# A change to a kernel

A Trainium2 kernel in raw Bass for eight cores. Each change is traced through the code before it is run; then its result is given, and at the end why.

## The reference

~~~python
import jax, jax.numpy as jnp
from jax import lax
import numpy as np
D_MODEL = 2048
BATCH = 1
SEQ = 8192
DEPTH = 1
EPS = 1e-6
MEM_LEN = 256
CHUNK = 128
A_GROUP_DIM = 128
A_GROUPS = D_MODEL // A_GROUP_DIM
A_WIDTH = A_GROUPS * A_GROUP_DIM
QK_NOPE = 128
QK_ROPE = 64
V_DIM = 128
MLA_HEADS = D_MODEL // V_DIM
Q_LORA = 512
KV_LORA = 512
MLA_WIDTH = MLA_HEADS * V_DIM
QK_DIM = QK_NOPE + QK_ROPE
ROPE_THETA = 10000.0
Q_BLOCK = 128
MEM_HEADS = 4
MEM_HEAD_DIM = D_MODEL // MEM_HEADS
MEM_WIDTH = MEM_HEADS * MEM_HEAD_DIM
N_BRANCH = 3
BRANCH_WIDTH = D_MODEL
IN_SIZES = (A_WIDTH, A_WIDTH, A_WIDTH,
            Q_LORA, KV_LORA, QK_ROPE, MLA_WIDTH,
            MEM_WIDTH, MEM_WIDTH)
IN_TOTAL = int(sum(IN_SIZES))
IN_SPLITS = [int(o) for o in np.cumsum(IN_SIZES)[:-1]]
kernel_name = "hybrid_gmlp_mla_memory_gated"
def rmsnorm(x, g):
    xf = x.astype(jnp.float32)
    xf = xf * lax.rsqrt(jnp.mean(xf * xf, axis=-1, keepdims=True) + EPS)
    return xf.astype(x.dtype) * g
def layernorm(x, g, b):
    xf = x.astype(jnp.float32)
    mu = jnp.mean(xf, axis=-1, keepdims=True)
    var = jnp.mean(jnp.square(xf - mu), axis=-1, keepdims=True)
    return ((xf - mu) * lax.rsqrt(var + EPS)).astype(x.dtype) * g + b
def rope_tables(positions):
    inv_freq = 1.0 / (ROPE_THETA ** (jnp.arange(0, QK_ROPE, 2, dtype=jnp.float32) / QK_ROPE))
    ang = positions.astype(jnp.float32)[..., None] * inv_freq
    return jnp.cos(ang), jnp.sin(ang)
def apply_rope(t, cos, sin):
    t1, t2 = jnp.split(t, 2, axis=-1)
    cos = cos.astype(t.dtype)
    sin = sin.astype(t.dtype)
    return jnp.concatenate([t1 * cos - t2 * sin, t2 * cos + t1 * sin], axis=-1)
def chunked_spatial_gating(u_raw, v_raw, ln_g, ln_b, w_s, b_s):
    B, S, _ = u_raw.shape
    u = jax.nn.gelu(u_raw)
    v = layernorm(jax.nn.gelu(v_raw), ln_g, ln_b)
    vc = v.reshape(B, S // CHUNK, CHUNK, A_GROUPS, A_GROUP_DIM)
    causal = jnp.tril(jnp.ones((CHUNK, CHUNK), dtype=w_s.dtype))
    ws = w_s * causal[None]
    sv = jnp.einsum('gts,bcsgd->bctgd', ws, vc) + b_s.T[None, None, :, :, None]
    return u * sv.reshape(B, S, A_WIDTH)
def latent_attention(c_q, c_kv, k_rope, cos, sin, q_norm_g, w_uq, kv_norm_g, w_ukv):
    B, S, _ = c_q.shape
    q = (rmsnorm(c_q, q_norm_g) @ w_uq).reshape(B, S, MLA_HEADS, QK_DIM)
    q_nope, q_pe = jnp.split(q, [QK_NOPE], axis=-1)
    q_pe = apply_rope(q_pe, cos[:, :, None, :], sin[:, :, None, :])
    q = jnp.concatenate([q_nope, q_pe], axis=-1)
    kv = (rmsnorm(c_kv, kv_norm_g) @ w_ukv).reshape(B, S, MLA_HEADS, QK_NOPE + V_DIM)
    k_nope, v = jnp.split(kv, [QK_NOPE], axis=-1)
    k_pe = apply_rope(k_rope, cos, sin)
    k_pe = jnp.broadcast_to(k_pe[:, :, None, :], (B, S, MLA_HEADS, QK_ROPE))
    k = jnp.concatenate([k_nope, k_pe], axis=-1)
    qh = q.transpose(0, 2, 1, 3)
    kh = k.transpose(0, 2, 1, 3)
    vh = v.transpose(0, 2, 1, 3)
    n_blk = S // Q_BLOCK
    q_blocks = qh.reshape(B, MLA_HEADS, n_blk, Q_BLOCK, QK_DIM).transpose(2, 0, 1, 3, 4)
    scale = QK_DIM ** -0.5
    key_pos = jnp.arange(S)
    def one_block(args):
        qi, bi = args
        s = jnp.einsum('bhqd,bhkd->bhqk', qi, kh).astype(jnp.float32) * scale
        q_pos = bi * Q_BLOCK + jnp.arange(Q_BLOCK)
        mask = key_pos[None, :] <= q_pos[:, None]
        s = jnp.where(mask[None, None], s, -1e30)
        p = jax.nn.softmax(s, axis=-1).astype(vh.dtype)
        return jnp.einsum('bhqk,bhkd->bhqd', p, vh)
    o = lax.map(one_block, (q_blocks, jnp.arange(n_blk)))
    return o.transpose(1, 0, 3, 2, 4).reshape(B, S, MLA_WIDTH)
def memory_attention(q_m, mem, mem_norm_g, w_mem_kv):
    B, S, _ = q_m.shape
    kv = rmsnorm(mem, mem_norm_g) @ w_mem_kv
    k_m, v_m = jnp.split(kv.reshape(B, MEM_LEN, 2, MEM_HEADS, MEM_HEAD_DIM), 2, axis=2)
    k_m, v_m = k_m[:, :, 0], v_m[:, :, 0]
    q = q_m.reshape(B, S, MEM_HEADS, MEM_HEAD_DIM)
    s = jnp.einsum('bshd,bmhd->bhsm', q, k_m).astype(jnp.float32) * (MEM_HEAD_DIM ** -0.5)
    p = jax.nn.softmax(s, axis=-1).astype(v_m.dtype)
    return jnp.einsum('bhsm,bmhd->bshd', p, v_m).reshape(B, S, MEM_WIDTH)
def hybrid_layer(x, mem, cos, sin, g_pre, w_in, a_ln_g, a_ln_b, a_w_s, a_b_s,
                 q_norm_g, w_uq, kv_norm_g, w_ukv, mem_norm_g, w_mem_kv,
                 w_gate, b_gate, w_branch, w_out, g_post):
    B, S, D = x.shape
    h = rmsnorm(x, g_pre)
    proj = h @ w_in
    u, v, z_a, c_q, c_kv, k_rope, z_b, q_m, z_m = jnp.split(proj, IN_SPLITS, axis=-1)
    y_a = chunked_spatial_gating(u, v, a_ln_g, a_ln_b, a_w_s, a_b_s) * jax.nn.silu(z_a)
    y_b = latent_attention(c_q, c_kv, k_rope, cos, sin, q_norm_g, w_uq, kv_norm_g, w_ukv) * jax.nn.silu(z_b)
    y_m = memory_attention(q_m, mem, mem_norm_g, w_mem_kv) * jax.nn.silu(z_m)
    y = jnp.stack([y_a, y_b, y_m], axis=2)
    p = jnp.einsum('bsnc,ncd->bsnd', y, w_branch)
    gates = jax.nn.sigmoid(h @ w_gate + b_gate).reshape(B, S, N_BRANCH, D)
    merged = jnp.sum(gates * p, axis=2)
    out = merged @ w_out
    return x + rmsnorm(out, g_post)
def setup_inputs(seed: int = 0) -> dict:
    key = jax.random.key(seed)
    ks = jax.random.split(key, 24)
    f32 = jnp.float32
    L, D = DEPTH, D_MODEL
    def w(k, shape, fan_in):
        return jax.random.normal(k, shape, f32) * (fan_in ** -0.5)
    def gain(k, shape):
        return 1.0 + 0.02 * jax.random.normal(k, shape, f32)
    def bias(k, shape):
        return 0.01 * jax.random.normal(k, shape, f32)
    return {
        "x": jax.random.normal(ks[0], (BATCH, SEQ, D), f32),
        "mem": jax.random.normal(ks[1], (BATCH, MEM_LEN, D), f32),
        "positions": jnp.broadcast_to(jnp.arange(SEQ, dtype=jnp.int32)[None], (BATCH, SEQ)),
        "g_pre": gain(ks[2], (L, D)),
        "w_in": w(ks[3], (L, D, IN_TOTAL), D),
        "a_ln_g": gain(ks[4], (L, A_WIDTH)),
        "a_ln_b": bias(ks[5], (L, A_WIDTH)),
        "a_w_s": w(ks[6], (L, A_GROUPS, CHUNK, CHUNK), CHUNK),
        "a_b_s": gain(ks[7], (L, A_GROUPS, CHUNK)),
        "q_norm_g": gain(ks[8], (L, Q_LORA)),
        "w_uq": w(ks[9], (L, Q_LORA, MLA_HEADS * QK_DIM), Q_LORA),
        "kv_norm_g": gain(ks[10], (L, KV_LORA)),
        "w_ukv": w(ks[11], (L, KV_LORA, MLA_HEADS * (QK_NOPE + V_DIM)), KV_LORA),
        "mem_norm_g": gain(ks[12], (L, D)),
        "w_mem_kv": w(ks[13], (L, D, 2 * MEM_WIDTH), D),
        "w_gate": w(ks[14], (L, D, N_BRANCH * D), D),
        "b_gate": bias(ks[15], (L, N_BRANCH * D)),
        "w_branch": w(ks[16], (L, N_BRANCH, BRANCH_WIDTH, D), BRANCH_WIDTH),
        "w_out": w(ks[17], (L, D, D), D),
        "g_post": gain(ks[18], (L, D)),
    }
def reference(x, mem, positions, g_pre, w_in, a_ln_g, a_ln_b, a_w_s, a_b_s,
              q_norm_g, w_uq, kv_norm_g, w_ukv, mem_norm_g, w_mem_kv,
              w_gate, b_gate, w_branch, w_out, g_post):
    cos, sin = rope_tables(positions)
    for l in range(DEPTH):
        x = hybrid_layer(x, mem, cos, sin, g_pre[l], w_in[l], a_ln_g[l], a_ln_b[l],
                         a_w_s[l], a_b_s[l], q_norm_g[l], w_uq[l], kv_norm_g[l], w_ukv[l],
                         mem_norm_g[l], w_mem_kv[l], w_gate[l], b_gate[l], w_branch[l],
                         w_out[l], g_post[l])
    return x
~~~

## The kernel

This version passes the check below. Parts that the changes do not touch are left out, as marked.

~~~python
import numpy as np
import concourse.bass as bass
import concourse.mybir as mybir
from concourse.bass_utils import run_bass_kernel_spmd
F32 = mybir.dt.float32
BF16 = mybir.dt.bfloat16
I32 = mybir.dt.int32
AF = mybir.ActivationFunctionType
ALU = mybir.AluOpType
AX = mybir.AxisListType
P = 128
S = 8192
D = 2048
NCORE = 8
TOK = 1024
EPS = 1e-6
PIECE = 2048
PAGE = 512
TWO_PI = float(2.0 * np.pi)
C1 = 6.28125
C2 = float(2.0 * np.pi - 6.28125)
PC = {}
# ... lines 23 to 26 left out
    PC[_name] = _n
    _n += _cnt
NPIECE = _n
SM_GPRE, SM_QNG, SM_KVG, SM_MEMG, SM_BGATE, SM_CST = 0, 16, 20, 24, 40, 88
SM_IF = 96
SM_N = 128
ROW_LNG, ROW_LNB, ROW_BS, ROW_GPOST = 0, 2048, 4096, 6144
def _fm_pieces(W):
    K, C = W.shape
    kc = K // P
    n = C // P
    t = W.reshape(kc, P, n, P).transpose(2, 1, 0, 3)
    if kc == 16:
        return np.ascontiguousarray(t).reshape(n, P, PIECE)
    raise ValueError
def _tm_pieces(W):
    K, C = W.shape
    g = C // 512
    t = W.reshape(4, 4, P, g, 512).transpose(3, 0, 2, 1, 4)
    return np.ascontiguousarray(t).reshape(g * 4, P, PIECE)
# ... lines 47 to 53 left out
    wu, wv, wza, wcq, wckv, wkr, wzb, wqm, wzm = [w_in[:, o[i]:o[i + 1]] for i in range(9)]
# ... lines 55 to 57 left out
    wcQ = np.ascontiguousarray(wcq.reshape(16, P, 512).transpose(1, 0, 2))
# ... lines 59 to 120 left out
class Sched:
    ENGS = ("pe", "act", "dve", "pool", "sp")
    def __init__(self):
        self.ops = []
        self.where = {}
    def place(self, name, *spans):
        pages = []
        for lo, n in spans:
            pages += [("pg", i) for i in range(lo // PAGE, (lo + n - 1) // PAGE + 1)]
        assert self.where.setdefault(name, tuple(pages)) == tuple(pages)
    def pages(self, names):
        out = {}
        for r in names:
            for q in self.where.get(r, (r,)):
                out[q] = None
        return tuple(out)
    def add(self, eng, fn, reads=(), writes=()):
        op = _Op()
        op.eng, op.fn, op.reads, op.writes = eng, fn, self.pages(reads), self.pages(writes)
        op.dma, op.key, op.ndma = False, None, 0
        op.idx = len(self.ops)
        self.ops.append(op)
        return op
    def dma(self, eng, fn, key, n, reads=(), writes=()):
        op = self.add(eng, fn, reads, writes)
        op.dma, op.key, op.ndma = True, key, n
        return op
# ... lines 148 to 219 left out
        def _(h):
            run("pe", h)
        @block.scalar
        def _(h):
            run("act", h)
        @block.vector
        def _(h):
            run("dve", h)
        @block.gpsimd
        def _(h):
            run("pool", h)
        @block.sync
        def _(h):
            run("sp", h)
def build():
# ... lines 235 to 254 left out
    sb = lambda name, shape, dtype: es.enter_context(nc.sbuf_tensor(name, shape, dtype))
    AR = sb("AR", [P, 205 * 512], BF16)
# ... lines 257 to 261 left out
    ps = es.enter_context(nc.psum_tensor("ps", [P, 8, 512], F32))
    sc = Sched()
    def v2(kb, n, dtype=BF16):
        o = int(kb * 512)
        a = AR[:, o:o + n * (1 if dtype == BF16 else 2)]
        return a if dtype == BF16 else a.bitcast(dtype)
    def v3(kb, a, b, dtype=BF16):
        return v2(kb, a * b, dtype).rearrange("p (a b) -> p a b", a=a)
    def place(name, kb, nkb):
        sc.place(name, (int(kb * 1024), int(nkb * 1024)))
    def pair(b):
        return ps[:, b:b + 2, :].rearrange("p b c -> p (b c)")
    def pregs(b, n=2):
        return tuple("ps%d" % (b + i) for i in range(n))
    def mm32(out_pair_b, w3, act3, h, ks):
        ins = None
        for k in ks:
            for half in range(2):
                ins = h.matmul(ps[:, out_pair_b + half, :], w3[:, k, :], act3(k)[:, half * 512:(half + 1) * 512],
                               start=(k == 0), stop=(k == 15))
        return ins
# ... lines 283 to 286 left out
    def load_piece(idx, dst_ap, region, key):
        def fn(h, sem, idx=idx, dst_ap=dst_ap):
            h.dma_start(out=dst_ap, in_=wts[idx]).then_inc(sem, 16)
        sc.dma("pool", fn, key, 1, writes=(region,))
    class WStream:
        def __init__(self, name, kbs, plist):
            self.name, self.plist = name, plist
            self.bufs = [v2(k, PIECE) for k in kbs]
            for i, k in enumerate(kbs):
                place((name, i), k, 4)
            self.issued = 0
            self.used = 0
        def _issue_upto(self, n):
            while self.issued < min(n, len(self.plist)):
                i = self.issued
                b = i % len(self.bufs)
                load_piece(self.plist[i], self.bufs[b], (self.name, b), "%s%d" % (self.name, b))
                self.issued += 1
        def next(self, held=0):
            i = self.used
            self._issue_upto(i + len(self.bufs) - held)
            self.used += 1
            b = i % len(self.bufs)
            return self.bufs[b], (self.name, b)
        def prefetch(self, n=None):
            self._issue_upto(self.used + (len(self.bufs) if n is None else n))
    cnt_ = {"eb": 0, "sb": 0, "pt": 0, "ob": 0, "mb": 0, "pp": 0, "sg": 0}
    def rot(name, n):
        v = cnt_[name] % n
        cnt_[name] += 1
        return v
# ... lines 318 to 323 left out
    wcq = v3(98, 16, 512)
# ... lines 325 to 344 left out
    CQN = ("cqn",)
# ... lines 346 to 356 left out
    def load_xa(u, parts):
        n, b = ORDER[u], u % 2
        per = 16 // parts
        for q in range(parts):
            def fn(h, sem, q=q):
                h.dma_start(out=v2(114 + 16 * b + 16 // parts * q, 512 * per), in_=xaT[n][:, q * per * 512:(q + 1) * per * 512]).then_inc(sem, 16)
            sc.dma("pool", fn, "xa%d_%d" % (b, q), 1, writes=(("xa", b, q),) if parts == 4 else tuple(("xa", b, r) for r in range(4)))
    ORDER = [1, 3, 0, 2, 5, 4, 7, 6, 9, 8, 11, 10, 13, 12, 15, 14]
    for q in range(4):
        def ld(h, sem, q=q):
            h.dma_start(out=wca[:, 4 * q:4 * q + 4, :], in_=wcA_d[:, 4 * q:4 * q + 4, :]).then_inc(sem, 16)
        sc.dma("pool", ld, "wcA%d" % q, 1, writes=(("wcA", q),))
        def ldx(h, sem, q=q):
            h.dma_start(out=v2(114 + 4 * q, 2048), in_=xaT[ORDER[0]][:, q * 2048:(q + 1) * 2048]).then_inc(sem, 16)
        sc.dma("pool", ldx, "xa0_%d" % q, 1, writes=(("xa", 0, q),))
    sc.dma("pool", lambda h, sem: h.dma_start(out=ident[:], in_=ident_d[:, :]).then_inc(sem, 16), "ident", 1, writes=("ident",))
    load_xa(1, 4)
    sc.dma("pool", lambda h, sem: h.dma_start(out=wcq[:, :, :], in_=wcQ_d[:, :, :]).then_inc(sem, 16), "wcQ", 1, writes=("wcQ",))
    def scale_w(ks, w_, reg):
        for k in ks:
            sc.add("dve", lambda h, k=k: h.tensor_scalar(out=w_[:, k, :], in0=w_[:, k, :], scalar1=small[:, SM_GPRE + k:SM_GPRE + k + 1],
                                                       scalar2=None, op0=ALU.mult), reads=(reg, "small"), writes=(reg,))
# ... lines 379 to 385 left out
        add = lambda *x, **y: ops.append(lambda: sc.add(*x, **y))
# ... lines 387 to 406 left out
    KPE = tuple(("kpe2", n) for n in range(16))
    v16 = lambda ap: ap.rearrange("p (n c) -> p n c", n=16)
    def ang_all(add, a, ra):
        for half in range(2):
            add("dve", lambda h, half=half: h.tensor_copy(out=stat[:, 192:224], in_=posi[:, half * 32:half * 32 + 32]), reads=("posi",), writes=("posf",))
            add("dve", lambda h, half=half: h.tensor_tensor(out=a[:, half * 1024:(half + 1) * 1024].rearrange("p (b f) -> p b f", f=32),
                                               in0=stat[:, 192:224].unsqueeze(2).broadcast_to([P, 32, 32]),
                                               in1=small[:, SM_IF:SM_IF + 32].unsqueeze(1).broadcast_to([P, 32, 32]), op=ALU.mult),
                reads=("posf", "small"), writes=(ra,))
# ... lines 416 to 422 left out
    def ang_own(add, a, ra):
        add("sp_dma", None)
        add("dve", lambda h: h.tensor_scalar(out=a, in0=scr[3][:, 0:1024].bitcast(I32), scalar1=invf, scalar2=None, op0=ALU.mult), reads=(("scr", 3), "small"), writes=(ra,))
# ... lines 426 to 431 left out
    XA = lambda b: tuple(("xa", b, q) for q in range(4))
    scale_cq = [True]
    NQ, NQ_ = 2, 2
# ... lines 435 to 450 left out
            def mm(h):
                ins = None
                for k in range(4 * q, 4 * q + 4):
                    xs = xt[:, k, b * 128:(b + 1) * 128]
                    if is_q:
                        ins = h.matmul(ps[:, bank, :], xs, wcq[:, k, :], start=(k == 0), stop=(k == 15))
                    else:
                        h.matmul(ps[:, bank, :], xs, wca[:, k, 0:512], start=(k == 0), stop=(k == 15))
                        ins = h.matmul(ps[:, kr, b * 64:(b + 1) * 64], xs, wca[:, k, 512:576],
                                       start=(k == 0 and (u >= NQ or b == 0)), stop=(k == 15), skip_group_check=(u < NQ))
                return ins
            sc.add("pe", mm, reads=(("xa", xb_, q), "wcQ" if is_q else ("wcA", q)), writes=pregs(bank, 1) + (() if is_q else pregs(kr, 1)))
        def lat_out(slot, bank):
            sc.add("dve", lambda h: h.tensor_copy(out=craw[:, slot, :], in_=ps[:, bank, :]), reads=pregs(bank, 1), writes=(("craw", slot),))
            sc.add("act", lambda h: h.activation(out=ckvn[:, 0, n * 512:(n + 1) * 512], in_=craw[:, slot, :], func=AF.Square, accum_out=ssq[:, slot:slot + 1]),
                   reads=(("craw", slot),), writes=(jk, sr))
# ... lines 467 to 492 left out
            def mm_bc(h):
                ins = None
                for k in range(16):
                    ins = h.matmul(ps[:, kr, 384:512], ones[:], sq[:, k, 0:128], start=(k == 0), stop=(k == 15))
                return ins
            sc.add("pe", mm_bc, reads=tuple(("sq", q) for q in range(4)) + ("ones",), writes=pregs(kr, 1))
        def mm_ms(h):
            ins = None
            for b in range(4):
                for k in range(16):
                    ins = h.matmul(ps[:, kr, 256 + b:257 + b], sq[:, k, b * 128:(b + 1) * 128], ones[:, 0:1], start=(k == 0), stop=(k == 15))
            return ins
# ... lines 505 to 529 left out
    def tile_tail(u):
# ... lines 531 to 537 left out
            def tr(h, i=i):
                ins = None
                for kk_ in range(2):
                    for b in range(4):
                        ins = h.transpose(tb[i][:, kk_ * 512 + b * 128:kk_ * 512 + (b + 1) * 128], cn[:, b, (2 * i + kk_) * 128:(2 * i + kk_ + 1) * 128], ident[:])
                return ins
            sc.add("pe", tr, reads=tuple(("cn", b) for b in range(4)) + ("ident",), writes=pregs(6 + i, 1))
        def trk(h):
            ins = None
            for b in range(4):
                ins = h.transpose(kt_[:, b * 128:(b + 1) * 128], kro[:, b, :, :].rearrange("p d c -> p (d c)"), ident[:])
            return ins
        sc.add("pe", trk, reads=("kro", "ident"), writes=pregs(kr, 1))
        for kk_ in range(2):
            sc.add("act", lambda h, kk_=kk_: h.activation(out=ckvn[:, kk_, tsl], in_=tb[0][:, kk_ * 512:(kk_ + 1) * 512], func=AF.Copy,
                                                         scale=small[:, SM_KVG + kk_:SM_KVG + kk_ + 1]), reads=pregs(6, 1) + ("small",), writes=(("ckvn", n),))
            sc.add("dve", lambda h, kk_=kk_: h.tensor_scalar(out=ckvn[:, 2 + kk_, tsl], in0=tb[1][:, kk_ * 512:(kk_ + 1) * 512],
                                                            scalar1=small[:, SM_KVG + 2 + kk_:SM_KVG + 3 + kk_], scalar2=None, op0=ALU.mult),
                   reads=pregs(7, 1) + ("small",), writes=(("ckvn", n),))
        sc.add("act", lambda h: h.activation(out=kpe2[:, tsl], in_=kt_[:, 0:512], func=AF.Copy), reads=pregs(kr, 1), writes=(("kpe2", n),))
        if own:
            j = n // 2
            bank = rot("mb", 4)
            qb = ps[:, bank, :].bitcast(BF16)
            def trq(h):
                ins = None
                for k in range(4):
                    ins = h.transpose(qb[:, k * 128:(k + 1) * 128], cn[:, 4, k * 128:(k + 1) * 128], ident[:])
                return ins
# ... lines 567 to 574 left out
        place(("kT", t), 80 + t, 1)
        sc.place(("vaug", t), (96 * 1024 + t * 4 * 258, 4 * 258))
    VAUG = tuple(("vaug", t) for t in range(16))
    yb = v3(113, 16, 1024)
    for h_ in range(16):
        place(("yb", h_), 113 + 2 * h_, 2)
    qn = [v2(145 + 2 * i, 1024) for i in range(2)]
    qr = [v2(149 + 2 * i, 1024) for i in range(2)]
    for i in range(2):
        for hf in range(2):
            place(("qn", i, 512 * hf), 145 + 2 * i + hf, 1)
            place(("qr", i, 512 * hf), 149 + 2 * i + hf, 1)
    pT = [v3(153 + 2 * i, 2, 512) for i in range(4)]
    for i in range(4):
        place(("pT", i), 153 + 2 * i, 2)
    maskb = v3(161, 8, 128)
    place("maskb", 161, 2)
    on = [v3(163 + i, 3, 128) for i in range(2)]
    for i in range(2):
        place(("on", i), 163 + i, 1)
    rcp = [stat[:, 96 + 4 * i:100 + 4 * i] for i in range(2)]
    QSC = float(192.0 ** -0.5)
    NHEAD = 16
    PASSES = ((0, 2), (3, 5), (6, 7))
    wsh = WStream("wh", (189, 193), [PC["head"] + h for h in range(16)])
    def head_weights():
        w, wr = wsh.next()
        return w.rearrange("p (k c) -> p k c", k=4), wr
    def steps_of(hd):
        out = []
        for pi, (ja, jb) in enumerate(PASSES):
            for G in range(jb + 1):
                jl = max(ja, G)
                n = (jb + 1 - jl) * 128
                m = 512 // n
                for p0 in range(0, 4, m):
                    out.append(dict(hd=hd, pi=pi, ja=ja, jb=jb, jl=jl, n=n, G=G, i=len(out),
                                    kes=[G * 8 + 2 * (p0 + q) for q in range(m)], last=False))
            out[-1]["last"] = True
        return out
    def rot(name, n):
        v = cnt_[name] % n
        cnt_[name] += 1
        return v
    def head_weights():
        w, wr = wsh.next()
        return w.rearrange("p (k c) -> p k c", k=4), wr
    def q_units(hd, wh, wr):
        units = []
        for half in range(2):
            hs = slice(half * 512, (half + 1) * 512)
            for kind in range(2):
                st = {}
                def part(ks, kind=kind, hs=hs, st=st):
                    if ks[0] == 0:
                        st["b"] = 4 + rot("eb", 2)
                    b = st["b"]
                    def fn(h, b=b):
                        ins = None
                        for k in ks:
                            ins = h.matmul(ps[:, b, :], wh[:, k, kind * 128:kind * 128 + 128], cqn[:, k, hs], start=(k == 0), stop=(k == 3))
                        return ins
                    sc.add("pe", fn, reads=(wr,) + CQN, writes=pregs(b, 1))
                    if ks[-1] != 3:
                        return
                    if kind == 0:
                        sc.add("dve", lambda h: h.tensor_scalar(out=qn[hd % 2][:, hs], in0=ps[:, b, :], scalar1=QSC, scalar2=None, op0=ALU.mult),
                               reads=pregs(b, 1), writes=(("qn", hd % 2, hs.start),))
                    else:
                        emit_qr(hd, hs, b)
                units.append(lambda part=part: part((0, 1)))
                units.append(lambda part=part: part((2, 3)))
        return units
    def emit_qr(hd, hs, b):
        sc.add("dve", lambda h: h.scalar_tensor_tensor(out=qr[hd % 2][:, hs], in0=ps[:, b, :], scalar=QSC, in1=Tq[:, hs], op0=ALU.mult, op1=ALU.mult),
               reads=pregs(b, 1) + ("Tq0", "Tq1"), writes=(("qr", hd % 2, hs.start),))
    def k_units(t, wh, wr):
        st = {}
        def part(ks):
            if ks[0] == 0:
                st["b"] = 4 + rot("eb", 2)
            b = st["b"]
            def fn(h):
                ins = None
                for k in ks:
                    ins = h.matmul(ps[:, b, :], wh[:, k, 256:384], ckvn[:, k, t * 512:(t + 1) * 512], start=(k == 0), stop=(k == 3))
                return ins
            sc.add("pe", fn, reads=(wr, ("ckvn", t)), writes=pregs(b, 1))
            if ks[-1] == 3:
                sc.add("dve", lambda h: h.tensor_copy(out=kT[:, t * 512:(t + 1) * 512], in_=ps[:, b, :]), reads=pregs(b, 1), writes=(("kT", t),))
        return [lambda: part((0, 1)), lambda: part((2, 3))]
    def v_units(t, wh, wr):
        st = {}
        def part(bis):
# ... lines 669 to 671 left out
            def fn(h):
                ins = None
                for bi in bis:
                    blk = t * 4 + bi
                    for k in range(4):
                        ins = h.matmul(ps[:, b, bi * 128:(bi + 1) * 128], ckvn[:, k, blk * 128:(blk + 1) * 128], wh[:, k, 384:512],
                                       start=(k == 0), stop=(k == 3))
                return ins
# ... lines 680 to 683 left out
        return [lambda: part((0, 1)), lambda: part((2, 3))]
    def tile_units(t, wh, wr):
        return k_units(t, wh, wr) + v_units(t, wh, wr)
    def emit_qk(s):
        sb = 2 * rot("sb", 2)
        s["sb"] = sb
        hd, n, G = s["hd"], s["n"], s["G"]
        c0, c1 = s["jl"] * 128, (s["jb"] + 1) * 128
        masked = G >= s["ja"]
        q_, r_ = qn[hd % 2], qr[hd % 2]
        def fn(h):
            for i, ke in enumerate(s["kes"]):
                for r in range(2):
                    kb = ke + r
                    h.matmul(ps[:, sb + r, i * n:(i + 1) * n], kT[:, kb * 128:(kb + 1) * 128], q_[:, c0:c1],
                             start=(i == 0), stop=False, skip_group_check=True)
            ins = None
            for i, ke in enumerate(s["kes"]):
                for r in range(2):
                    kb = ke + r
                    ins = h.matmul(ps[:, sb + r, i * n:(i + 1) * n], kpe2[:, kb * 128:(kb + 1) * 128],
                                   r_[:, c0:c1], start=False, stop=True, skip_group_check=True)
            return ins
        sc.add("pe", fn, reads=tuple(sorted({("kT", ke // 4) for ke in s["kes"]})) + tuple(sorted({("kpe2", ke // 4) for ke in s["kes"]}))
               + tuple(("qn", hd % 2, o) for o in (0, 512)) + tuple(("qr", hd % 2, o) for o in (0, 512)),
               writes=pregs(sb))
    def emit_exp(s):
        w = s["n"] * len(s["kes"])
        pt = rot("pt", 4)
        s["pt"] = pt
        sb = s["sb"]
        sc.add("act", lambda h: h.activation(out=pT[pt][:, :, 0:w], in_=ps[:, sb:sb + 2, 0:w], func=AF.Exp), reads=pregs(sb), writes=(("pT", pt),))
    def emit_min(s):
        if s["G"] < s["ja"]:
            return
        k0, m, n, pt = s["kes"][0] % 8, len(s["kes"]), s["n"], s["pt"]
        for r in range(2):
            ev = pT[pt][:, r, 0:m * n].rearrange("p (i c) -> p i c", c=n)[:, :, 0:128]
            mv = maskb.rearrange("p (i r) c -> p r i c", r=2)[:, r, k0 // 2:k0 // 2 + m, :]
            sc.add("dve", lambda h, ev=ev, mv=mv: h.tensor_tensor(out=ev, in0=ev, in1=mv, op=ALU.min), reads=(("pT", pt), "maskb"), writes=(("pT", pt),))
    def emit_pv(s):
        if s["i"] in first_of_pass:
            cnt_["cur"] = 6 + rot("ob", 2)
        ob = cnt_["cur"]
        pt, n = s["pt"], s["n"]
        def fn(h):
            ins = None
            for i, ke in enumerate(s["kes"]):
                for r in range(2):
                    kb = ke + r
                    for j in range(s["jl"], s["jb"] + 1):
                        o = (j - s["ja"]) * 129
                        ins = h.matmul(ps[:, ob, o:o + 129], pT[pt][:, r, i * n + (j - s["jl"]) * 128:i * n + (j - s["jl"] + 1) * 128],
                                       vaug[:, kb, :], start=(kb == 0 and j == s["ja"]), stop=(kb == 8 * j + 7), skip_group_check=True)
            return ins
        sc.add("pe", fn, reads=(("pT", pt),) + tuple(sorted({("vaug", ke // 4) for ke in s["kes"]})), writes=pregs(ob, 1))
        return ob
    def emit_final(s, ob):
        hd, ja, nj = s["hd"], s["ja"], s["jb"] + 1 - s["ja"]
        f = ob - 6
        ov = ps[:, ob, 0:nj * 129].rearrange("p (j c) -> p j c", c=129)
        sc.add("dve", lambda h: h.reciprocal(out=rcp[f][:, 0:nj], in_=ov[:, :, 128]), reads=pregs(ob, 1), writes=(("rcp", f),))
        for j in range(nj):
            sc.add("dve", lambda h, j=j: h.tensor_scalar(out=on[f][:, j, :], in0=ov[:, j, 0:128], scalar1=rcp[f][:, j:j + 1], scalar2=None, op0=ALU.mult),
                   reads=pregs(ob, 1) + (("rcp", f),), writes=(("on", f),))
        def tr():
            b = 4 + rot("eb", 2)
            tb = ps[:, b, :].bitcast(BF16)
            def fn(h):
                ins = None
                for j in range(nj):
                    ins = h.transpose(tb[:, j * 128:(j + 1) * 128], on[f][:, j, :], ident[:])
                return ins
            sc.add("pe", fn, reads=(("on", f), "ident"), writes=pregs(b, 1))
            sc.add("dve", lambda h: h.tensor_copy(out=yb[:, hd, ja * 128:(ja + nj) * 128], in_=tb[:, 0:nj * 128]), reads=pregs(b, 1), writes=(("yb", hd),))
        return tr
    for u in range(16):
        if u == 0:
            tile_main(0)
            scale_w(range(16), wcq, "wcQ")
            sc.dma("pool", lambda h, sem: h.dma_start(out=tri[:], in_=tri_d[:, :]).then_inc(sem, 16), "tri", 1, writes=("tri",))
        else:
            tile_main(u)
        if u + 2 < 16:
            load_xa(u + 2, 1)
        if u == 2:
            wsh.prefetch()
        if 1 <= u < 6:
            for op in qops[3 * (u - 1):3 * u]:
                op()
    sc.dma("pool", lambda h, sem: h.dma_start(out=v2(161, 1024), in_=mask_d[:, :]).then_inc(sem, 16), "mask", 1, writes=("maskb",))
    sc.add("dve", lambda h: h.memset(vaug[:, :, 128:129], 1.0), writes=VAUG)
    all_steps = []
    for hd in range(NHEAD):
        all_steps += steps_of(hd)
    per_head = len(all_steps) // NHEAD
    n_c = len([s for s in all_steps[:per_head] if s["pi"] == 2])
    n_ab = per_head - n_c
    first_of_pass = {s["i"] for q, s in enumerate(all_steps[:per_head]) if q == 0 or all_steps[q - 1]["last"]}
    wh0, wr0 = head_weights()
    for t in range(6):
        for u in tile_units(t, wh0, wr0):
            u()
        if t == 1:
            tile_tail(15)
            sc.add("act", lambda h: h.activation(out=rstd_o, in_=rstd_o, func=AF.Sqrt, bias=EPS, scale=1.0 / D), reads=("rstd_o",), writes=("rstd_o",))
    for u in q_units(0, wh0, wr0):
        u()
    rest = []
    for t in range(6, 16):
        rest += tile_units(t, wh0, wr0)
    fill, done, span_ = rest, 0, n_ab
    HT_KB = [165 + 2 * k for k in range(8)] + [2 * k for k in range(8)]
    hT = lambda k: v2(HT_KB[k], 1024)
    for k in range(16):
        place(("hT", k), HT_KB[k], 2)
    HT = tuple(("hT", k) for k in range(16))
    STG_KB = [32 + 4 * i for i in range(8)] + [137, 141]
    stg = [v2(kb, 1024, F32) for kb in STG_KB]
    for i in range(10):
        place(("stg", i), STG_KB[i], 4)
    def load_stg(k):
        i = 8 + k % 2 if k < 8 else k - 8
        sc.dma("sp", lambda h, sem: h.dma_start(out=stg[i], in_=xoT_d[:, k * 1024:(k + 1) * 1024]).then_inc(sem, 16), "stg%d" % i, 1, writes=(("stg", i),))
    def scale_stg(k):
        i = 8 + k % 2 if k < 8 else k - 8
        sc.add("dve", lambda h: h.scalar_tensor_tensor(out=hT(k), in0=stg[i], scalar=small[:, SM_GPRE + k:SM_GPRE + k + 1],
                                                     in1=rstd_o, op0=ALU.mult, op1=ALU.mult), reads=(("stg", i), "rstd_o", "small"), writes=(("hT", k),))
    MSC = float(512.0 ** -0.5)
    pl_z = []
    for c in range(16):
        pl_z.append(PC["zb"] + c)
        if c >= 4 and c < 12:
            pl_z += [PC["memk"] + 2 * (c - 4), PC["memk"] + 2 * (c - 4) + 1]
    pl_z += [q for c in range(16) for q in (PC["zm"] + c, PC["memv"] + c)]
    RING = (181, 185, 16, 20, 24, 28)
    wsz = WStream("wz", RING, pl_z)
    memn = v3(189, 16, 256)
    place("memn", 189, 8)
    msq = v3(64, 16, 256)
    place("msq", 64, 8)
    kmT = v3(72, 16, 256)
    place("kmT", 72, 8)
    vm = v3(80, 2, 2048)
    place("vm", 80, 8)
    Ah = [v3(88 + 8 * i, 16, 256) for i in range(2)]
    for i in range(2):
        for q in range(8):
            place(("Ah", i, q), 88 + 8 * i + q, 1)
    pm = v3(104, 2, 1024)
    for i in range(2):
        place(("pm", i), 104 + 2 * i, 2)
    rs = v2(108, 1024, F32)
    place("rs", 108, 4)
    zt = [v2(145 + 2 * i, 1024) for i in range(2)]
    tmpb = [v2(149 + 2 * i, 1024) for i in range(2)]
    for i in range(2):
        place(("zt", i), 145 + 2 * i, 2)
        place(("tmpb", i), 149 + 2 * i, 2)
    ym = v3(32, 16, 1024)
    for k in range(16):
        place(("ym", k), 32 + 2 * k, 2)
    pend = {}
    emit_qk(all_steps[0])
    emit_exp(all_steps[0])
    for g, s in enumerate(all_steps):
        i, hd = s["i"], s["hd"]
        if i == n_ab and hd + 1 < NHEAD:
            whn, wrn = head_weights()
            fill = q_units(hd + 1, whn, wrn)
            for t in range(6):
                fill += tile_units(t, whn, wrn)
            done, span_, base = 0, n_c, n_ab
        elif i == 0:
            if hd > 0:
                fill = []
                for t in range(6, 16):
                    fill += tile_units(t, whn, wrn)
            done, span_, base = 0, n_ab - 1, 0
        if hd == NHEAD - 1:
            if i == 0:
                wsz.prefetch(2)
            if i == n_ab:
                for k in range(8, 16):
                    load_stg(k)
                wsz.prefetch()
                sc.dma("pool", lambda h, sem: h.dma_start(out=v2(189, 4096), in_=memT[:, :]).then_inc(sem, 16), "memn", 1, writes=("memn",))
            if i >= n_ab + 5 and i - n_ab - 5 < 8:
                scale_stg(8 + i - n_ab - 5)
        if hd == 0 and i >= 4 and i < 12:
            sl = slice((i - 4) * 128, (i - 3) * 128)
            sc.add("dve", lambda h, sl=sl: h.reciprocal(out=rstd_o[:, sl], in_=rstd_o[:, sl]), reads=("rstd_o",), writes=("rstd_o",))
        if 1 <= hd < 9:
            if i == 0:
                load_stg(hd - 1)
            if i == n_ab:
                scale_stg(hd - 1)
        if g + 1 < len(all_steps):
            emit_qk(all_steps[g + 1])
            emit_exp(all_steps[g + 1])
        emit_min(s)
        goal = min(len(fill), -(-len(fill) * (i - base + 1) // span_))
        while done < goal:
            fill[done]()
            done += 1
        if i == per_head - 1:
            fill, done = [], 0
        if g in pend:
            pend.pop(g)()
        for s in ([all_steps[g - 1]] if g else []) + ([s] if g + 1 == len(all_steps) else []):
            ob = emit_pv(s)
            if s["last"]:
                pend[g + 2] = emit_final(s, ob)
    for g in sorted(pend):
        pend[g]()
    def next_pair():
        return 2 * rot("pp", 3)
    def single():
        return 6 + rot("sg", 2)
    def proj(ws, act3, act_regs, parts=(range(16),)):
        w, wr = ws.next()
        w3 = w.rearrange("p (k c) -> p k c", k=16)
        b = next_pair()
        for ks in parts:
            sc.add("pe", lambda h, ks=ks: mm32(b, w3, act3, h, ks), reads=(wr,) + tuple(act_regs[ks.start:ks.stop]), writes=pregs(b))
        return b
    def mem_k(c):
        w, wr = wsz.next()
        w3 = w.rearrange("p (k c) -> p k c", k=16)
        bank = single()
        def mm(h):
            ins = None
            for k in range(16):
                ins = h.matmul(ps[:, bank, 0:256], w3[:, k, :], memn[:, k, :], start=(k == 0), stop=(k == 15))
            return ins
        sc.add("pe", mm, reads=(wr, "memn"), writes=pregs(bank, 1))
        sc.add("act", lambda h: h.activation(out=kmT[:, c, :], in_=ps[:, bank, 0:256], func=AF.Copy), reads=pregs(bank, 1), writes=("kmT",))
    sc.add("dve", lambda h: h.tensor_tensor(out=msq, in0=memn, in1=memn, op=ALU.mult), reads=("memn",), writes=("msq",))
    for c in range(16):
        b = proj(wsz, hT, HT, (range(8), range(8, 12), range(12, 16)) if c == 0 else (range(16),))
        z = zt[c % 2]
        sc.add("act", lambda h, b=b, z=z: h.activation(out=z, in_=pair(b), func=AF.Silu), reads=pregs(b), writes=(("zt", c % 2),))
        sc.add("dve", lambda h, c=c, z=z: h.tensor_tensor(out=yb[:, c, :], in0=yb[:, c, :], in1=z, op=ALU.mult),
               reads=(("yb", c), ("zt", c % 2)), writes=(("yb", c),))
        if c == 0:
            bank = single()
            def mm_ssm(h, bank=bank):
                ins = None
                for k in range(16):
                    ins = h.matmul(ps[:, bank, 0:256], ones[:], msq[:, k, :], start=(k == 0), stop=(k == 15))
                return ins
            sc.add("pe", mm_ssm, reads=("msq", "ones"), writes=pregs(bank, 1))
            mtmp = v2(88, 256, F32)
            mrst = v2(89, 256, F32)
            sc.add("act", lambda h, bank=bank: h.activation(out=mtmp, in_=ps[:, bank, 0:256], func=AF.Sqrt, bias=EPS, scale=1.0 / D),
                   reads=pregs(bank, 1), writes=(("Ah", 0, 0),))
            sc.add("dve", lambda h: h.reciprocal(out=mrst, in_=mtmp), reads=(("Ah", 0, 0),), writes=(("Ah", 0, 1),))
            for k in range(16):
                sc.add("dve", lambda h, k=k: h.scalar_tensor_tensor(out=memn[:, k, :], in0=memn[:, k, :], scalar=small[:, SM_MEMG + k:SM_MEMG + k + 1],
                                                                  in1=mrst, op0=ALU.mult, op1=ALU.mult),
                       reads=("memn", ("Ah", 0, 1), "small"), writes=("memn",))
        if c >= 4 and c < 12:
            mem_k(2 * (c - 4))
            mem_k(2 * (c - 4) + 1)
    QRING = (153, 157, 161, 189, 193, 197)
    vbank = 6
    for c in range(16):
        b = proj(wsz, hT, HT)
        sc.add("act", lambda h, b=b, c=c: h.activation(out=ym[:, c, :], in_=pair(b), func=AF.Silu), reads=pregs(b), writes=(("ym", c),))
        grp, kq = c // 4, c % 4
        w, wr = wsz.next()
        w3 = w.rearrange("p (k c) -> p k c", k=4)
        def mm_vm(h, w3=w3, kq=kq):
            ins = None
            for mb in range(2):
                for kk in range(4):
                    ins = h.matmul(ps[:, 6 + mb, :], memn[:, kq * 4 + kk, mb * 128:(mb + 1) * 128], w3[:, kk, :],
                                   start=(kq == 0 and kk == 0), stop=(kq == 3 and kk == 3))
            return ins
        sc.add("pe", mm_vm, reads=(wr, "memn"), writes=pregs(6, 2))
        if kq == 3:
            for mb in range(2):
                sc.add("dve", lambda h, mb=mb, grp=grp: h.tensor_copy(out=vm[:, mb, grp * 512:(grp + 1) * 512], in_=ps[:, 6 + mb, :]),
                       reads=pregs(6 + mb, 1), writes=("vm",))
    wsq = WStream("wq", (153, 157, 161) + RING[0:6], [PC["qm"] + i for i in range(16)])
    wsq.prefetch()
    def absorb_units(hm):
        pcs = [wsq.next(q) for q in range(4)]
        units = []
        for q in range(8):
            def unit(q=q):
                bank = single()
                def mm(h):
                    ins = None
                    for i2 in range(2):
                        fi = 2 * q + i2
                        for dc in range(4):
                            ins = h.matmul(ps[:, bank, i2 * 256:(i2 + 1) * 256], pcs[dc][0][:, fi * 128:(fi + 1) * 128], kmT[:, hm * 4 + dc, :],
                                           start=(dc == 0), stop=(dc == 3))
                    return ins
                sc.add("pe", mm, reads=tuple(p_[1] for p_ in pcs) + ("kmT",), writes=pregs(bank, 1))
                dst = Ah[hm % 2][:, 2 * q:2 * q + 2, :].rearrange("p a b -> p (a b)")
                if q % 2:
                    sc.add("act", lambda h: h.activation(out=dst, in_=ps[:, bank, :], func=AF.Copy, scale=MSC), reads=pregs(bank, 1), writes=(("Ah", hm % 2, q),))
                else:
                    sc.add("dve", lambda h: h.tensor_scalar(out=dst, in0=ps[:, bank, :], scalar1=MSC, scalar2=None, op0=ALU.mult),
                           reads=pregs(bank, 1), writes=(("Ah", hm % 2, q),))
            units.append(unit)
        return units
    pms = [v3(104, 2, 1024), v3(197, 2, 1024)]
    for i in range(2):
        for mb in range(2):
            place(("pm", i, mb), (104, 197)[i] + 2 * mb, 2)
    def mem_scores(hm):
        A_, pm_ = Ah[hm % 2], pms[hm % 2]
        for mb in range(2):
            b = next_pair()
            def mm_sm(h, mb=mb, b=b):
                ins = None
                for k in range(16):
                    for half in range(2):
                        ins = h.matmul(ps[:, b + half, :], A_[:, k, mb * 128:(mb + 1) * 128], hT(k)[:, half * 512:(half + 1) * 512],
                                       start=(k == 0), stop=(k == 15))
                return ins
            sc.add("pe", mm_sm, reads=tuple(("Ah", hm % 2, q) for q in range(8)) + HT, writes=pregs(b))
            sc.add("act", lambda h, mb=mb, b=b: h.activation(out=pm_[:, mb, :], in_=pair(b), func=AF.Exp), reads=pregs(b), writes=(("pm", hm % 2, mb),))
    def mem_sums(hm, units):
        pm_ = pms[hm % 2]
        b = next_pair()
        def mm_rs(h):
            ins = None
            for half in range(2):
                for mb in range(2):
                    ins = h.matmul(ps[:, b + half, :], ones[:], pm_[:, mb, half * 512:(half + 1) * 512], start=(mb == 0), stop=(mb == 1))
            return ins
        sc.add("pe", mm_rs, reads=(("pm", hm % 2, 0), ("pm", hm % 2, 1), "ones"), writes=pregs(b))
        for q in range(4):
            sl = slice(q * 256, q * 256 + 256)
            sc.add("dve", lambda h, sl=sl: h.reciprocal(out=rs[:, sl], in_=pair(b)[:, sl]), reads=pregs(b), writes=("rs",))
            for un in units[2 * q:2 * q + 2]:
                un()
    def mem_values(hm):
        pm_ = pms[hm % 2]
        for dc in range(4):
            c = hm * 4 + dc
            b = next_pair()
            t_ = tmpb[dc % 2]
            def mm_ym(h, c=c, b=b):
                ins = None
                for half in range(2):
                    for mb in range(2):
                        ins = h.matmul(ps[:, b + half, :], vm[:, mb, c * 128:(c + 1) * 128], pm_[:, mb, half * 512:(half + 1) * 512],
                                       start=(mb == 0), stop=(mb == 1))
                return ins
            sc.add("pe", mm_ym, reads=(("pm", hm % 2, 0), ("pm", hm % 2, 1), "vm"), writes=pregs(b))
            sc.add("dve", lambda h, b=b, t_=t_: h.tensor_tensor(out=t_, in0=pair(b), in1=rs, op=ALU.mult), reads=pregs(b) + ("rs",), writes=(("tmpb", dc % 2),))
            sc.add("dve", lambda h, c=c, t_=t_: h.tensor_tensor(out=ym[:, c, :], in0=ym[:, c, :], in1=t_, op=ALU.mult),
                   reads=(("ym", c), ("tmpb", dc % 2)), writes=(("ym", c),))
    for un in absorb_units(0):
        un()
    mem_scores(0)
    for un in absorb_units(1):
        un()
    for hm in range(4):
        mem_sums(hm, absorb_units(hm + 2) if hm < 2 else [])
        if hm < 3:
            mem_scores(hm + 1)
        mem_values(hm)
    vg = v3(64, 8, 2048)
    for j in range(8):
        for g in range(4):
            place(("vg", j, g), 64 + 4 * j + g, 1)
    YA_KB = (153, 189, 197, 96)
    yag = [v3(k, 4, 1024) for k in YA_KB]
    ya = lambda c: yag[c // 4][:, c % 4, :]
    for c in range(16):
        place(("ya", c), YA_KB[c // 4] + 2 * (c % 4), 2)
    lnt = [v2(104 + 2 * i, 512, F32) for i in range(4)]
    for i in range(4):
        place(("lnt", i), 104 + 2 * i, 2)
    bsb = [v2(161 + 2 * i, 512, F32) for i in range(2)]
# ... lines 1065 to 1071 left out
    mvs = bst[:, 192:208].rearrange("p (j t) -> p j t", t=2)
    pl_a = [PC["v"] + i for i in range(16)] + [PC["u"] + c for c in range(16)] + [PC["za"] + c for c in range(16)]
    wsa = WStream("wa", RING, pl_a)
    wsa.prefetch()
    sc.dma("pool", lambda h, sem: h.dma_start(out=v2(149, 2048), in_=wsT_d[:, :]).then_inc(sem, 16), "wsTb", 1, writes=("wsTb",))
    for grp in range(4):
        for kq in range(4):
            w, wr = wsa.next()
            w3 = w.rearrange("p (k c) -> p k c", k=4)
            for j in range(8):
                def mm_vt(h, w3=w3, kq=kq, j=j):
                    ins = None
                    for kk in range(4):
                        ins = h.matmul(ps[:, j, :], hT(kq * 4 + kk)[:, j * 128:(j + 1) * 128], w3[:, kk, :],
                                       start=(kq == 0 and kk == 0), stop=(kq == 3 and kk == 3))
                    return ins
# ... lines 1088 to 1100 left out
    def ld_row(dst, off, key, region):
        sc.dma("sp", lambda h, sem: h.dma_start(out=dst, in_=rows_d[0:1, off:off + 512].to_broadcast([P, 512])).then_inc(sem, 16), key, 1, writes=(region,))
# ... lines 1103 to 1105 left out
        def ld():
            ld_row(lnt[i], ROW_LNG + 512 * g, "lnt%d" % i, ("lnt", i))
            ld_row(lnt[i + 1], ROW_LNB + 512 * g, "lnt%d" % (i + 1), ("lnt", i + 1))
        for j in range(8):
            def unit(j=j):
                if j == 0:
                    ld()
                vs = vg[:, j, g * 512:(g + 1) * 512]
                sc.add("dve", lambda h: h.scalar_tensor_tensor(out=vs, in0=vs, scalar=mvs[:, j, 0:1], in1=lnt[i], op0=ALU.subtract, op1=ALU.mult),
                       reads=(("vg", j, g), "bst", ("lnt", i)), writes=(("vg", j, g),))
                sc.add("dve", lambda h: h.scalar_tensor_tensor(out=vs, in0=vs, scalar=mvs[:, j, 1:2], in1=lnt[i + 1], op0=ALU.mult, op1=ALU.add),
                       reads=(("vg", j, g), "bst", ("lnt", i + 1)), writes=(("vg", j, g),))
# ... lines 1118 to 1131 left out
            def mm(h):
                ins = None
                for gi in range(4):
                    g = gq * 4 + gi
                    ins = h.matmul(ps[:, bank, gi * 128:(gi + 1) * 128], vg[:, j, g * 128:(g + 1) * 128], wsTb[:, g, :], start=True, stop=True)
                return ins
# ... lines 1138 to 1167 left out
    NORD = (1, 2, 0)
# ... lines 1169 to 1175 left out
    for c in range(16):
        for q, n in enumerate(NORD):
# ... lines 1178 to 1191 left out
            b2 = next_pair()
            def mm_b(h, b2=b2, w3=w3, yfn=yfn):
                ins = None
                for k in range(16):
                    for half in range(2):
                        ins = h.matmul(ps[:, b2 + half, :], w3[:, k, :], yfn(k)[:, half * 512:(half + 1) * 512], start=(k == 0), stop=(k == 15))
                return ins
# ... lines 1199 to 1212 left out
    WO_KB = [0, 4, 8, 12, 165, 169, 173, 177]
# ... lines 1214 to 1219 left out
    NY = 4
    XO_KB = (121, 129, 189, 197)
    YO_KB = (137, 96, 104, 145)
# ... lines 1223 to 1236 left out
    MG = tuple(("mg", c) for c in range(16))
    def load_xob(j):
        sc.dma("sp", lambda h, sem: h.dma_start(out=xob[j % NY], in_=xo_d[j * 128:(j + 1) * 128, :]).then_inc(sem, 16),
               "xob%d" % (j % NY), 1, writes=(("xob", j % NY),))
    def out_mm(j, grp, bank):
        def mm(h):
            ins = None
            for k in range(16):
                ins = h.matmul(ps[:, bank, :], mg(k)[:, j * 128:(j + 1) * 128], wop[grp * 4 + k // 4][0].rearrange("p (k c) -> p k c", k=4)[:, k % 4, :],
                               start=(k == 0), stop=(k == 15))
            return ins
        sc.add("pe", mm, reads=MG + tuple(wop[grp * 4 + q][1] for q in range(4)), writes=pregs(bank, 1))
# ... lines 1249 to 1251 left out
    for grp in range(2):
# ... lines 1253 to 1288 left out
    for i, s in enumerate(sem_names):
        sems[s] = es.enter_context(nc.semaphore("s%d" % i))
# ... lines 1291 to 1295 left out
def kernel(**inputs):
    per_core = prep_inputs(inputs)
    nc = build()
    in_maps = [d for _, d in per_core]
    res = run_bass_kernel_spmd(nc, in_maps, core_ids=list(range(NCORE)))
    out = np.zeros((1, S, D), np.float32)
    for (idx, _), r in zip(per_core, res.results):
        out[0, idx] = r["y"]
    return out
~~~

## The check

Each version is built for the chip and then run in the instruction-level simulator with its race detector on. The run must end, and the outputs must be finite and agree with the reference within bounds. A version can fail by a data race, a semaphore race, a deadlock, NaN or inf, wrong values, a read of memory that it has not written, or a refusal by the build. The simulator fills memory that was never written with NaN and refuses most reads of bytes that still belong to an earlier tile. The race detector takes semaphore waits and drains, with what follows from them, as order. Queue order serves between TensorE's matmuls and transposes, except in the row-tile case below; on another engine it does not order a compute instruction's write after an earlier compute instruction's read, whatever the distance. It also counts as data races, when nothing orders them, two engines on one PSUM bank and 32-partition quadrant, reads included; two matmuls from different row tiles of one tiling mode into one bank and quadrant; and two Pool instructions in which different Q7 cores both read or both write the same 16 partitions, the cores being counted from each operand's start partition. A wait on an engine's compute instruction covers its earlier compute instructions. Most reads of SBUF or PSUM bytes last written under another tensor's name are refused, padding included.

## Change 1, to the kernel above

~~~diff
--- before.py
+++ after.py
@@ -587,6 +587,8 @@
     pT = [v3(153 + 2 * i, 2, 512) for i in range(4)]
     for i in range(4):
         place(("pT", i), 153 + 2 * i, 2)
+    rt1 = v2(143, 512, F32)
+    place("rt1", 143, 2)
     maskb = v3(161, 8, 128)
     place("maskb", 161, 2)
     on = [v3(163 + i, 3, 128) for i in range(2)]
@@ -747,7 +749,7 @@
             sc.add("dve", lambda h, j=j: h.tensor_scalar(out=on[f][:, j, :], in0=ov[:, j, 0:128], scalar1=rcp[f][:, j:j + 1], scalar2=None, op0=ALU.mult),
                    reads=pregs(ob, 1) + (("rcp", f),), writes=(("on", f),))
         def tr():
-            b = 4 + rot("eb", 2)
+            b = ob
             tb = ps[:, b, :].bitcast(BF16)
             def fn(h):
                 ins = None
@@ -760,12 +762,13 @@
     for u in range(16):
         if u == 0:
             tile_main(0)
-            scale_w(range(16), wcq, "wcQ")
             sc.dma("pool", lambda h, sem: h.dma_start(out=tri[:], in_=tri_d[:, :]).then_inc(sem, 16), "tri", 1, writes=("tri",))
         else:
             tile_main(u)
         if u + 2 < 16:
             load_xa(u + 2, 1)
+        if u == 1:
+            scale_w(range(16), wcq, "wcQ")
         if u == 2:
             wsh.prefetch()
         if 1 <= u < 6:
@@ -815,9 +818,11 @@
         pl_z.append(PC["zb"] + c)
         if c >= 4 and c < 12:
             pl_z += [PC["memk"] + 2 * (c - 4), PC["memk"] + 2 * (c - 4) + 1]
-    pl_z += [q for c in range(16) for q in (PC["zm"] + c, PC["memv"] + c)]
+    for i in range(8):
+        pl_z += [PC["zm"] + i, PC["memv"] + 2 * i, PC["memv"] + 2 * i + 1]
+    pl_z += [PC["qm"] + i for i in range(16)] + [PC["zm"] + 8 + i for i in range(8)]
     RING = (181, 185, 16, 20, 24, 28)
-    wsz = WStream("wz", RING, pl_z)
+    wsz = WStream("wz", RING + (153, 157, 161), pl_z)
     memn = v3(189, 16, 256)
     place("memn", 189, 8)
     msq = v3(64, 16, 256)
@@ -843,6 +848,12 @@
     ym = v3(32, 16, 1024)
     for k in range(16):
         place(("ym", k), 32 + 2 * k, 2)
+    def mixed(hd, wh, wr):
+        a = q_units(hd, wh, wr)
+        out = []
+        for t in range(6):
+            out += tile_units(t, wh, wr) + a[2 * t:2 * t + 2]
+        return out
     pend = {}
     emit_qk(all_steps[0])
     emit_exp(all_steps[0])
@@ -850,9 +861,7 @@
         i, hd = s["i"], s["hd"]
         if i == n_ab and hd + 1 < NHEAD:
             whn, wrn = head_weights()
-            fill = q_units(hd + 1, whn, wrn)
-            for t in range(6):
-                fill += tile_units(t, whn, wrn)
+            fill = mixed(hd + 1, whn, wrn)
             done, span_, base = 0, n_c, n_ab
         elif i == 0:
             if hd > 0:
@@ -866,7 +875,7 @@
             if i == n_ab:
                 for k in range(8, 16):
                     load_stg(k)
-                wsz.prefetch()
+                wsz.prefetch(6)
                 sc.dma("pool", lambda h, sem: h.dma_start(out=v2(189, 4096), in_=memT[:, :]).then_inc(sem, 16), "memn", 1, writes=("memn",))
             if i >= n_ab + 5 and i - n_ab - 5 < 8:
                 scale_stg(8 + i - n_ab - 5)
@@ -947,13 +956,14 @@
             mem_k(2 * (c - 4) + 1)
     QRING = (153, 157, 161, 189, 193, 197)
     vbank = 6
-    for c in range(16):
+    def gate_m(c):
         b = proj(wsz, hT, HT)
-        sc.add("act", lambda h, b=b, c=c: h.activation(out=ym[:, c, :], in_=pair(b), func=AF.Silu), reads=pregs(b), writes=(("ym", c),))
+        sc.add("act", lambda h: h.activation(out=ym[:, c, :], in_=pair(b), func=AF.Silu), reads=pregs(b), writes=(("ym", c),))
+    def mem_v(c):
         grp, kq = c // 4, c % 4
         w, wr = wsz.next()
         w3 = w.rearrange("p (k c) -> p k c", k=4)
-        def mm_vm(h, w3=w3, kq=kq):
+        def mm_vm(h):
             ins = None
             for mb in range(2):
                 for kk in range(4):
@@ -963,10 +973,13 @@
         sc.add("pe", mm_vm, reads=(wr, "memn"), writes=pregs(6, 2))
         if kq == 3:
             for mb in range(2):
-                sc.add("dve", lambda h, mb=mb, grp=grp: h.tensor_copy(out=vm[:, mb, grp * 512:(grp + 1) * 512], in_=ps[:, 6 + mb, :]),
+                sc.add("dve", lambda h, mb=mb: h.tensor_copy(out=vm[:, mb, grp * 512:(grp + 1) * 512], in_=ps[:, 6 + mb, :]),
                        reads=pregs(6 + mb, 1), writes=("vm",))
-    wsq = WStream("wq", (153, 157, 161) + RING[0:6], [PC["qm"] + i for i in range(16)])
-    wsq.prefetch()
+    for c in range(8):
+        mem_v(2 * c)
+        gate_m(c)
+        mem_v(2 * c + 1)
+    wsq = wsz
     def absorb_units(hm):
         pcs = [wsq.next(q) for q in range(4)]
         units = []
@@ -1046,6 +1059,9 @@
         un()
     for hm in range(4):
         mem_sums(hm, absorb_units(hm + 2) if hm < 2 else [])
+        if hm >= 2:
+            for c in range(4 * hm, 4 * hm + 4):
+                gate_m(c)
         if hm < 3:
             mem_scores(hm + 1)
         mem_values(hm)
~~~

### Trace

1. The hunks in order.
 - `rt1` at KB 143 to 145, a name and a page placement.
 - `tr()` takes PSUM bank `ob` (6 or 7) instead of a bank from `eb` (4 or 5).
 - `scale_w` on `wcq` moves from after tile u=0 to after tile u=1.
 - `pl_z` gets a new tail, and `wsz` gets nine slots, adding KB 153, 157 and 161.
 - `mixed()` interleaves the next head's Q units with its tile units and replaces the old `fill`.
 - `wsz.prefetch()` becomes `prefetch(6)`.
 - The zm/memv loop is split into `gate_m` and `mem_v`, called in a new order. `wsq = wsz`.
 - `gate_m(8..15)` moves into the `hm >= 2` trips.

2. `rt1`: does any operation use it? No printed line reads or writes the view, and `place` only records pages. It overlaps `("stg", 9)` at 141 to 145, but a placement without an access adds no operation. Closed.

3. `b = ob` in `tr`: could bank `ob` already hold a newer pass? The pass lengths from `steps_of` are as follows. Pass 0 has 4+2+1=7 steps. Pass 1 has 16+2+1=19. Pass 2 has 14+1=15. The total is 41, so n_c=15 and n_ab=26. If the last PV is emitted in trip g, `pend[g + 2]` runs two trips later, while the other bank of 6/7 is accumulating. Bank `ob` returns at least 7 trips later, and its first matmul has `start=True`. The DVE reads of `ov` carry `pregs(ob, 1)`, and the transposes write the same region, so they are ordered after those reads. The output is 384 bf16 columns (768 B), inside the bank. The copy out reads `pregs(b, 1)`. It holds.

4. `scale_w` moved: does a Q matmul read `wcq` before it is scaled? `ORDER` is [1, 3, 0, 2, ...] and own tiles use `j = n // 2`. The exact `is_q` condition is in `tile_main`, which is left out. With own tiles being the even ones, the first is u=2, and the scale is emitted in trip u=1. Nothing printed contradicts this. The region "wcQ" keeps reads and writes tied either way.

5. The nine-slot ring: do slots 6 to 8 destroy `pT`, `maskb` or `on`? `prefetch(2)` issues pieces 0 and 1. `prefetch(6)` at i == n_ab issues up to 6, slots 0 to 5 only. The first `wsz.next()` comes in `proj` after the step loop and issues up to 9, slots 6, 7 and 8. These cover KB 153 to 165, after every `emit_pv` and the remaining `pend` have been emitted. `place((self.name, i), k, 4)` gives these slots the same pages as `pT`, `maskb` and `on`, so the DMAs have tracked predecessors. Slot 8 ends at 165, where `hT` 0 begins. No overlap.

6. Holding four pieces in `absorb_units`: `wsq.next(q)` issues up to i+9-q, so the highest index is i+8-q. The oldest held piece is i-q, whose slot is reused only by i-q+9. That one is not issued. The units passed to `mem_sums` are emitted before the following `gate_m` calls `next`. No held piece is overwritten.

7. The order of pieces against calls: does each `next()` get the piece its caller means? The printed list tail is
 `pl_z += [PC["zm"] + i, PC["memv"] + 2 * i, PC["memv"] + 2 * i + 1]`.
 The calls are `mem_v(2 * c)`, `gate_m(c)`, `mem_v(2 * c + 1)`. The first part of the list has 16 zb and 16 memk pieces, so index 32 begins the tail, and the c loop consumes exactly 32.
 - c=0: index 32 is zm+0, taken by `mem_v(0)`. Index 33 is memv+0, taken by `gate_m(0)`. Index 34 is memv+1, taken by `mem_v(1)`, which is right.
 - c=3: index 41 is zm+3 to `mem_v(6)`, 42 is memv+6 to `gate_m(3)`, and 43 is memv+7 to `mem_v(7)`.
 - c=7: index 53 is zm+7 to `mem_v(14)`, 54 is memv+14 to `gate_m(7)`, and 55 is memv+15 to `mem_v(15)`.
 The count is right (24 pieces), but the roles are swapped. `WStream.next` looks only at `self.used` and does not reorder. Therefore `vm` is formed with gate weights for every even K quarter in every column group, and `ym` for c 0 to 7 is the Silu of a product with memory value weights in another layout. The data is finite.

8. Does anything later correct it? `vm` is written only by the copy in `mem_v`, and `ym` 0 to 7 is then multiplied by the attention result in `mem_values`. The memory branch is wrong over all heads, and half its gates are wrong. The sizes are of order one, so this does not round away.

9. The rest of the list: pieces 56 to 71 are qm 0 to 15, taken by four `absorb_units`. Then zm+8 to zm+15 are taken by `gate_m(8..11)` at hm=2 and `gate_m(12..15)` at hm=3. Each comes before `mem_values(hm)` reads the same `ym`. These agree.

10. PSUM in this part: `mem_v` accumulates in banks 6 and 7 over four calls. `gate_m` uses `next_pair`, banks 0 to 5. No `single()` falls between the kq calls, so no start flag clears an open group.

11. `mixed`: is the list still complete? `q_units` returns 8 entries, consumed by t=0..3, so the total is 24+8=32. At trip 14 of pass 2 the goal is ceil(32·14/15)=30. The Q units end at index 23, before the next head's first `emit_qk`.

12. But does tile 0 get overwritten too early? Units 0 to 3 are K and V of tile 0. The goal is 3 after the first trip (i=26) and 5 after the second (i=27). The step at i=26 has kes [0, 2], blocks 0 to 3, `("vaug", 0)`. Its QK was emitted in trip 25, so kT is safe. Its PV is emitted at the end of trip 27, since the loop emits `all_steps[g - 1]` after the fill. Unit 3, the second half of V for tile 0, runs in the fill of trip 27, before that PV. The copy into `vaug` is in the left-out lines of `v_units`. If it is with the last part, PV of blocks 0 to 3 for queries j=6, 7 uses the next head's values. Before the change this unit had index 11 and came in the sixth trip of the pass. The tracked order then fixes the wrong sequence without a race. For tile 1, unit 9 comes in the fifth trip and its PV in the third, so only tile 0 is touched.

13. Forecast: two faults, both giving finite wrong numbers. The piece order of step 7 is certain from printed lines. The `vaug` order of step 12 depends on unseen lines but gives the same kind of failure. Page tracking leaves no unordered access, the waits stay satisfiable, and no operand becomes illegal. The run should end and the comparison with the reference should fail.

Verdict before the run: it gives wrong values (chance of passing: 2 in 100).

### Result

The version gave wrong values.

~~~text
output 0 (1, 8192, 2048): relative error 1.144e-01 (under 2e-2 is asked for); farthest at (0, 6541, 1322): -0.38823944330215454 for -1.5543155670166016
~~~

## Trying a fix

Steps 7 and 12 found the faults that likely make up the relative error 1.144e-01: swapped zm and memv pieces in `pl_z`, and `mixed` emitting tile 0's V units before the old head's last PV. At (0, 6541, 1322) the value is -0.388 instead of -1.554.

~~~diff
--- before.py
+++ after.py
@@ -820,5 +820,5 @@
             pl_z += [PC["memk"] + 2 * (c - 4), PC["memk"] + 2 * (c - 4) + 1]
     for i in range(8):
-        pl_z += [PC["zm"] + i, PC["memv"] + 2 * i, PC["memv"] + 2 * i + 1]
+        pl_z += [PC["memv"] + 2 * i, PC["zm"] + i, PC["memv"] + 2 * i + 1]
     pl_z += [PC["qm"] + i for i in range(16)] + [PC["zm"] + 8 + i for i in range(8)]
     RING = (181, 185, 16, 20, 24, 28)
@@ -851,7 +851,7 @@
     def mixed(hd, wh, wr):
         a = q_units(hd, wh, wr)
-        out = []
+        out = a[:4]
         for t in range(6):
-            out += tile_units(t, wh, wr) + a[2 * t:2 * t + 2]
+            out += tile_units(t, wh, wr) + a[2 * t + 4:2 * t + 6]
         return out
     pend = {}
~~~

The list now follows the calls: memv, zm, memv. With four Q units first, tile 0's V units have indices 6 and 7. The goals are 5 in trip 27 and 7 in trip 28, so both follow the PV at the end of trip 27, whichever unit carries the copy. Later tiles keep more distance, and the count stays 32. The remaining risk is the moved `scale_w`, since the calls that emit its readers stand in left-out lines. Chance of passing: 88 in 100.

The patched version passed the check.

The run confirms that the two hunks together cure the failure; it was not run on a chip. The piece hunk mends printed lines. The `mixed` hunk was never tested alone. It is needed only if left-out lines of `v_units` emit the copy into `vaug` with the V units themselves, which no printed line shows. It gives up part of the interleave: four Q units lead. In "before the old head's last PV", the PV that counts is the one of i=26; even patched, tile 0's V units precede the head's last.

## Why change 1 failed

`WStream.next` returns the piece at `self.used`, so the n-th call gets the n-th list entry; the rule comes from the code. Before the change each trip called `proj` and then took the memv piece, just as the list queued them.

For `vaug`, tracking keeps the order of emission, right or wrong. Before the change eight Q units stood ahead of tile 0. A chip would load the same wrong pieces (not run).

The trace in hindsight. The forecast of wrong values was right, and step 7 decided it; its indices 32 to 34, 41 to 43 and 53 to 55 recount correctly.

Step 12 also recounts correctly: goals 3 and 5, and unit 3 before the PV of the step at i=26. Step 12 counts it as a second fault. When the values reach `vaug` rests on left-out lines.

Step 4 rested on a guess about `tile_main`. The passing run leaves the other changes without a reported fault, among them the nine-slot ring, bank `ob` and the moved `scale_w`.

To carry over. When a change reorders the consumers or the list of a positional weight stream, write out the piece list beside the sequence of `next()` calls for one trip and match roles, since equal counts and clean slot tracking do not show a swap.
